# A change to a kernel

A Trainium2 kernel in raw Bass. Each change is traced through the code before it is run; then its result is given, and at the end why.

## The inputs

From the reference program:

~~~python
D_MODEL = 1024
BATCH = 1
SEQ = 512
DEPTH = 2
CHUNK = 64
HEAD_DIM = 64
ATT_HEADS = 6
ATT_WIDTH = ATT_HEADS * HEAD_DIM
ATT_LEFT_CHUNKS = 8
ATT_BAND = (ATT_LEFT_CHUNKS + 1) * CHUNK
REL_CLIP = 128
CONV_WIDTH = D_MODEL // 4
CONV_KERNEL = 31
RET_HEADS = 6
RET_WIDTH = RET_HEADS * HEAD_DIM
D_MIX = ATT_WIDTH + CONV_WIDTH + RET_WIDTH
D_IN = 3 * ATT_WIDTH + 2 * CONV_WIDTH + 4 * RET_WIDTH
SPLITS = (ATT_WIDTH, 2 * ATT_WIDTH, 3 * ATT_WIDTH,
          3 * ATT_WIDTH + 2 * CONV_WIDTH,
          3 * ATT_WIDTH + 2 * CONV_WIDTH + RET_WIDTH,
          3 * ATT_WIDTH + 2 * CONV_WIDTH + 2 * RET_WIDTH,
          3 * ATT_WIDTH + 2 * CONV_WIDTH + 3 * RET_WIDTH)
D_FF = 4 * D_MODEL
ROPE_BASE = 10000.0
EPS = 1e-6
NEG_INF = -1e30
DEPTH_2 = 1
ATTN_PATTERNS = ((128, 1), (512, 4), (2048, 16))
N_PATTERNS = 3
HEADS_PER_PATTERN = 4
N_ATTN_HEADS = N_PATTERNS * HEADS_PER_PATTERN
ATTN_WIDTH = N_ATTN_HEADS * HEAD_DIM
Q_BLOCK = 128
REL_BUCKETS = 32
def setup_inputs(seed=0):
    out = dict(first_inputs(seed))
    for name, value in second_inputs(seed + 1).items():
        if name != "x":
            out[name + "_2"] = value
    return out
def setup_inputs(seed=0):
    import zlib
    import numpy as np
    out = dict(_drawn_inputs(seed))
    spreads = {}
    factors = {'norm_mlp_pre': 3.026,
     'norm_mlp_post': 3.213,
     'conv_ln_g': 3.414,
     'conv_ln_b': 3.704,
     'ffn1_norm_2': 8.0,
     'mix_norm_2': 8.0,
     'ssm_a_re_2': 64.0,
     'ssm_a_im_2': 58.008,
     'ssm_log_dt_2': 64.0,
     'ssm_b_re_2': 64.0,
     'ssm_b_im_2': 64.0,
     'ssm_c_re_2': 64.0,
     'ssm_c_im_2': 64.0,
     'rel_table_2': 2.776,
     'mem_norm_2': 8.0,
     'ffn2_norm_2': 24.754,
     'final_norm_2': 8.006}
    for name, (base, spread) in spreads.items():
        noise = np.random.default_rng([zlib.crc32(name.encode()), seed]).standard_normal(out[name].shape)
        drawn = base * np.exp(spread * noise) if base else spread * noise
        out[name] = __import__('jax').numpy.asarray(drawn.astype(out[name].dtype))
    for name, factor in factors.items():
        out[name] = (out[name] * factor).astype(out[name].dtype)
    return out
~~~

## The kernel

This version passes the check below. Parts that the changes do not touch are left out, as marked.

~~~python
from contextlib import ExitStack
import concourse.bass as bass
import numpy as np
from concourse import mybir
F32 = mybir.dt.float32
F32R = mybir.dt.float32r
I32 = mybir.dt.int32
ALU = mybir.AluOpType
ACT = mybir.ActivationFunctionType
AX_X = mybir.AxisListType.X
P = 128
SEQ = 512
TOKT = SEQ // P
DM = 1024
KD = DM // P
DEPTH = 2
# ... lines 17 to 19 left out
RET_HEADS = 6
# ... lines 21 to 51 left out
WSIZE = KD * WCOLS
# ... lines 53 to 58 left out
def number(*parts):
# ... lines 60 to 64 left out
    units = 0
    groups = []
    for n, b in enumerate(pieces):
        b.n, b.slot = n, n % 2
        b.tiles = b.w // P if b.kind == "feat" else (MEMT if b.src == "w_kv" else TOKT)
        b.u0 = units
# ... lines 71 to 81 left out
        b.t0 = sum(groups[:b.g])
# ... lines 83 to 89 left out
class Turn:
# ... lines 91 to 94 left out
    def loads(self, n):
        return (n // 2 + 1) * 16 + self.i * (self.dn * 8)
# ... lines 97 to 100 left out
ONCE = Turn()
# ... lines 102 to 128 left out
def third_pieces():
    out, start = [], {}
    def ffn(name):
# ... lines 132 to 136 left out
        for j in range(DM // WCOLS):
# ... lines 138 to 155 left out
    for g, narrow in ((1, False), (2, True), (0, True)):
        start[f"gate{g}"] = len(out)
        for c in range(0, DM, WCOLS):
            out.append(Piece(0, col + g * DM + c, WCOLS, KD, "feat", "w_in2", narrow=narrow))
    start["glu"] = len(out)
    for c in range(0, DM, WCOLS):
        out.append(Piece(0, DM + c, WCOLS, 4, "feat", "w_glu"))
        out.append(Piece(0, c, WCOLS, 4, "feat", "w_glu"))
    start["attn_up"] = len(out)
    for c in range(0, DM, WCOLS):
        out.append(Piece(0, c, WCOLS, 2, "feat", "w_attn_up"))
    start["xattn_up"] = len(out)
    for c in range(0, DM, WCOLS):
        out.append(Piece(0, c, WCOLS, 4, "feat", "w_xattn_up"))
    start["w_out2"] = len(out)
    for c in range(0, DM, WCOLS):
# ... lines 172 to 174 left out
def build(nc, ins, outs):
    A = ins
    third_part, AT2 = third_pieces()
    plan = number(*(layer_pieces() for _ in range(DEPTH)), third_part)
    n1 = (len(plan) - len(third_part)) // DEPTH
    plan2 = plan[DEPTH * n1:]
    with ExitStack() as ctx:
# ... lines 182 to 186 left out
        w_raw = at("w_raw", [P, 2, WSIZE], F32, 0)
        w_hi = at("w_hi", [P, 2, WSIZE], F32R, 16)
        w_lo = at("w_lo", [P, 2, WSIZE], F32R, 32)
        x_sb = at("x_sb", [P, KD, SEQ], F32, 48)
# ... lines 191 to 193 left out
        OZ = FZ + 88
        out_sb = at("out_sb", [P, KD, SEQ], F32, OZ)
        CZ = OZ + 16
# ... lines 197 to 200 left out
        rs = at("rs", [P, SEQ], F32, CZ + 2)
# ... lines 202 to 230 left out
        probs_t = out_sb[:, 5:7, :]
        conv_rs = out_sb[:, 7, :]
# ... lines 233 to 236 left out
        sq_f = at("sq_f", [P, KD, SEQ], F32, FZ + 64)
# ... lines 238 to 241 left out
        o_ps = ctx.enter_context(nc.psum_tensor("mixed", [P, SEQ], F32))
        ret_ring = [bank[2], bank[3], s_ps[0], s_ps[1]]
        ret_bank = [bank[0], bank[1], o_ps]
        consts_in, more_consts_in, eps_made = sem("consts_in"), sem("more_consts_in"), sem("eps_made")
        first_par_in = sem("first_par_in")
        x_in = [sem(f"x_in{k}") for k in range(KD // 2)]
        names = ["w_in0", "w_in1", "w_rounded", "w_rest", "units", "g_free", "par_in", "tab_in", "squares", "conv_inv", "ret_spread", "sq_added",
                 "norm_sum", "norm_root", "norm_turned", "norm_inv", "norm_spread", "normed", "norm_hi", "h_ready", "x_done", "dve_own",
                 "centred", "maxed", "taps", "ln_mean", "ln_sq_s", "ln_var", "ln_root", "ret_inv", "ret_scaled", "ret_gated", "ln_done", "rot_ps", "rot_cos", "rot_done",
                 "score_ps", "ring_read", "rg_gate", "exped", "inverted", "scaled", "turned_ps", "turned", "mixed_ps", "att_out",
                 "ret_ps", "ret_sc_s", "ret_mix", "ret_out", "f_sq", "f_hi_s", "f_ready", "act_own", "rs_ready", "pool_r", "cg_sig", "silu", "silu_r"]
        S = {n: sem(n) for n in names}
        w_in_s = [S["w_in0"], S["w_in1"]]
        def view(buf, b):
            return buf[:, b.slot, 0:b.kt * b.w].rearrange("p (k c) -> p k c", k=b.kt)
        def load_block(sp, b, t=ONCE):
            if b.n >= 2:
                sp.wait_ge(S["w_rounded"], t.n(b.n - 1))
                sp.wait_ge(S["w_rest"], t.n(b.n - 1))
            size = b.kt * b.w
            sp.dma_start(w_raw[:, b.slot, 0:size], A["w"][t.n(b.n), :, 0:size]).then_inc(w_in_s[b.slot], 16)
        def piece_of(n, t):
            if isinstance(t.i, int):
                n, t = t.n(n), ONCE
            return (plan[n], t) if n < len(plan) else (None, t)
        def round_block(act, n, t=ONCE):
            b, t = piece_of(n, t)
            if b is None:
                return
            act.wait_ge(w_in_s[b.slot], t.loads(b.n))
            if b.n >= 2:
                act.wait_ge(S["units"], t.u(plan[b.n - 2].u1))
            size = b.kt * b.w
            act.activation(w_hi[:, b.slot, 0:size], w_raw[:, b.slot, 0:size], ACT.Copy).then_inc(S["w_rounded"], 1)
        def rest_block(dve, n, t=ONCE):
            b, t = piece_of(n, t)
            if b is None:
                return
            dve.wait_ge(S["w_rounded"], t.n(b.n + 1))
            size = b.kt * b.w
            dve.tensor_tensor(w_lo[:, b.slot, 0:size], w_raw[:, b.slot, 0:size],
                              w_hi[:, b.slot, 0:size].bitcast(F32), ALU.subtract).then_inc(S["w_rest"], 1)
        def product(pe, b, hi, lo, t=ONCE, ready=None, k0=None, width=SEQ, tokens=None, between=None, halfway=None, tile_ready=None, each=None):
            tokens = tokens or (lambda m: lambda a: a[:, m * P:(m + 1) * P])
            pe.wait_ge(S["w_rest"], t.n(b.n + 1))
            k0 = b.k0 if k0 is None else k0
            wh, wl = view(w_hi, b), view(w_lo, b)
            for m in range(b.tiles):
                if b.first and b.need[m]:
                    pe.wait_ge(S["g_free"], t.t(b.need[m]))
                for k in range(b.kt):
                    if ready is not None and m == 0:
                        pe.wait_ge(S["h_ready"], ready + k + 1)
# ... lines 295 to 313 left out
                mm.then_inc(S["units"], 1)
# ... lines 315 to 320 left out
        def partial(pe, b, hi, lo, ks, ready=None):
            if ks[0] == 0:
                pe.wait_ge(S["w_rest"], b.n + 1)
            wh, wl = view(w_hi, b), view(w_lo, b)
            for k in ks:
                if ready is not None:
                    pe.wait_ge(S["h_ready"], ready + k + 1)
                for m in range(b.tiles):
# ... lines 329 to 335 left out
                    if k == b.kt - 1:
                        mm.then_inc(S["units"], 1)
# ... lines 338 to 341 left out
        def norm_squares(act, i, src, sq, wait=None, tiles=range(KD)):
            for k in tiles:
                if wait is not None:
                    act.wait_ge(wait[0], wait[1] + k + 1)
                act.activation(sq[:, k, :], src[:, k, :], ACT.Square).then_inc(S["squares"], 1)
        def norm_add(pe, i, sq, k, n=SEQ):
            pe.wait_ge(S["squares"], KD * (i - 1) + k + 1)
            mm = pe.matmul(o_ps[:, 0:n], ones[:], sq[:, k, :], start=k == 0, stop=k == KD - 1)
            if k == KD - 1:
                mm.then_inc(S["norm_sum"], 1)
        MEM_NORM = 2 + 4 * DEPTH
        def added_by(i):
            return (KD - 3) * (i if i < MEM_NORM else i - 1)
        def squares_added(pool, i, sq):
            base = added_by(i) - (KD - 3)
            for k in range(1, KD - 2):
                pool.wait_ge(S["squares"], KD * (i - 1) + k + 1)
                if k > 1:
                    pool.wait_ge(S["sq_added"], base + k - 1)
                pool.tensor_tensor(sq[:, 0, :], sq[:, 0, :], sq[:, k, :], ALU.add).then_inc(S["sq_added"], 1)
        def norm_of_added(pe, i, sq):
            added_total(pe, i, sq)
            norm_turn(pe, i)
            norm_spread(pe, i)
        def added_total(pe, i, sq):
            pe.wait_ge(S["sq_added"], added_by(i))
            pe.matmul(o_ps[:], ones[:], sq[:, 0, :], start=True, stop=False)
            for k in (KD - 2, KD - 1):
                norm_add(pe, i, sq, k)
        def norm_turn(pe, i, n=SEQ):
            pe.wait_ge(S["norm_root"], i)
            for q in range(n // P):
                mm = pe.matmul(o_ps[:, q:q + 1], rs[0:1, P * q:P * q + P], ones[0:1, 0:1], start=True, stop=True)
            mm.then_inc(S["norm_turned"], 1)
        def norm_spread(pe, i, n=SEQ):
            pe.wait_ge(S["norm_inv"], i)
            for q in range(n // P):
                mm = pe.matmul(t_ps[:, P * q:P * q + P], inverse[:, q:q + 1].broadcast_to([P, P]), ident[:],
                               start=True, stop=True)
            mm.then_inc(S["norm_spread"], 1)
        def norm_rooted(act, i, n=SEQ):
            act.wait_ge(S["norm_sum"], i)
            act.activation(rs[0:1, 0:n], o_ps[0:1, 0:n], ACT.Sqrt, scale=1.0 / DM,
                           bias=eps_c[0:1, 0:1]).then_inc(S["norm_root"], 1)
        def norm_inverse(dve, i, n=SEQ):
            dve.wait_ge(S["norm_turned"], i)
            dve.reciprocal(inverse[:, 0:n // P], o_ps[:, 0:n // P]).then_inc(S["norm_inv"], 1)
        def norm_scale(dve, i, k, src, dst, gain, n=SEQ):
            if i and k == 0:
                dve.wait_ge(S["norm_spread"], i)
            dve.scalar_tensor_tensor(out=dst[:, k, :], in0=src[:, k, :], scalar=gain[:, k:k + 1], in1=t_ps[:, 0:n],
                                     op0=ALU.mult, op1=ALU.mult).then_inc(S["normed"], 1)
        def split_hi(act, j, src, wait_sem, wait_base, hi=h_hi):
            for k in range(KD):
                act.wait_ge(wait_sem, wait_base + k + 1)
                act.activation(hi[:, k, :], src[:, k, :], ACT.Copy).then_inc(S["norm_hi"], 1)
        def pre_norm_dve(dve, i, j, gain, n=SEQ, src=x_sb, tmp=out_sb, hi=h_hi, lo=h_lo, inverse_done=False):
            if i and not inverse_done:
                norm_inverse(dve, i, n)
            for k in range(KD + 1):
                if k < KD:
                    norm_scale(dve, i, k, src, tmp, gain, n)
                if k:
                    dve.wait_ge(S["norm_hi"], KD * j + k)
                    dve.tensor_tensor(lo[:, k - 1, :], tmp[:, k - 1, :], hi[:, k - 1, :].bitcast(F32),
                                      ALU.subtract).then_inc(S["h_ready"], 1)
        def raw_hi(act, k, gain):
            act.activation(h_hi[:, k, :], x_sb[:, k, :], ACT.Copy, scale=gain[:, k:k + 1]).then_inc(S["norm_hi"], 1)
        def raw_rest(dve, j, k, gain):
            dve.wait_ge(S["norm_hi"], KD * j + k + 1)
            dve.scalar_tensor_tensor(out=h_lo[:, k, :], in0=x_sb[:, k, :], scalar=gain[:, k:k + 1],
                                     in1=h_hi[:, k, :].bitcast(F32), op0=ALU.mult,
                                     op1=ALU.subtract).then_inc(S["h_ready"], 1)
        def post_norm_dve(dve, i, gain, normed, j, next_gain):
            norm_inverse(dve, i)
            for k in range(KD):
                norm_scale(dve, i, k, out_sb, out_sb, gain)
                if k:
                    raw_rest(dve, j, k - 1, next_gain)
                dve.wait_ge(S["normed"], normed + k + 1)
                dve.tensor_tensor(x_sb[:, k, :], x_sb[:, k, :], out_sb[:, k, :], ALU.add).then_inc(S["x_done"], 1)
            raw_rest(dve, j, KD - 1, next_gain)
        def split_x(act, i, sq, gain, wait, tiles=range(KD)):
            for k in tiles:
                act.wait_ge(wait[0], wait[1] + k + 1)
                raw_hi(act, k, gain)
                act.activation(sq[:, k, :], x_sb[:, k, :], ACT.Square).then_inc(S["squares"], 1)
        OPENING = [(q, k) for k in range(5) for q in range(2)] + [
            (0, 5), (0, 6), (0, 7), "sum", (1, 5), "turn", (1, 6), "spread", (1, 7)]
        FIRST_OPENING = [(0, k) for k in range(6)] + [
            (1, 0), (1, 1), (0, 6), (0, 7), "sum", (1, 2), (1, 3), (1, 4), "turn", (1, 5), (1, 6), "spread", (1, 7)]
        def opening(pe, pair, i, sq, ready, order=OPENING):
            waited = 0
            for at in order:
                if at == "sum":
                    added_total(pe, i, sq)
# ... lines 438 to 441 left out
                else:
                    b, k = pair[at[0]], at[1]
                    if k == 0:
                        pe.wait_ge(S["w_rest"], b.n + 1)
# ... lines 446 to 448 left out
                    wh, wl = view(w_hi, b), view(w_lo, b)
                    for m in range(b.tiles):
# ... lines 451 to 457 left out
                        if k == KD - 1:
                            mm.then_inc(S["units"], 1)
        def open_act(act, i, b):
            round_block(act, b.n + 2)
            norm_rooted(act, i)
            act.wait_ge(S["norm_spread"], i)
            act.activation(rs[:], t_ps[:], ACT.Copy).then_inc(S["rs_ready"], 1)
        def open_dve(dve, i, b):
            norm_inverse(dve, i)
            rest_block(dve, b.n + 2)
# ... lines 468 to 474 left out
        W_OUT = 14
        UP = [18, 34]
        DOWN = [26, 42]
        PAIRS = RET_HEADS // 2
# ... lines 479 to 489 left out
        slot0 = {b.i: sum(slots_of(c) for c in plan[SOFT_AT:b.i]) for b in plan[SOFT_AT:N_IN]}
        N_SLOT = sum(slots_of(c) for c in plan[SOFT_AT:N_IN])
# ... lines 492 to 498 left out
        PER_LAYER = dict(
# ... lines 500 to 503 left out
            ret_ps=TOKT * RET_HEADS, ret_sc_s=TOKT * RET_HEADS, ret_mix=TOKT * RET_HEADS, ret_out=PAIRS, f_sq=32,
            f_hi_s=32, f_ready=32, act_own=2, x_done=2 * KD, tab_in=64, h_ready=3 * KD, norm_hi=3 * KD, normed=2 * KD,
            rs_ready=2, pool_r=15, cg_sig=2)
        def counts(lay):
            return lambda name, v: lay * PER_LAYER[name] + v
        def begin_sync(sp):
            x_rows = A["x"].rearrange("(k p) t -> p k t", p=P)
            def load_x(k):
                sp.dma_start(x_sb[:, k:k + 2, :], x_rows[:, k:k + 2, :]).then_inc(x_in[k // 2], 16)
            sp.dma_start(pars[0][:, 0:100], A["par1"][0]).then_inc(first_par_in, 16)
            load_block(sp, plan[0])
# ... lines 515 to 519 left out
            load_block(sp, plan[1])
# ... lines 521 to 527 left out
        def begin_gpsimd(pool):
            squares_added(pool, 1, out_sb)
        def begin_scalar(act):
            gain = layer_gains(0)["mix_pre"]
            act.wait_ge(eps_made, 2)
            round_block(act, 0)
            act.wait_ge(first_par_in, 16)
            for k in range(KD):
                act.wait_ge(x_in[k // 2], 16)
                raw_hi(act, k, gain)
                act.activation(out_sb[:, k, :], x_sb[:, k, :], ACT.Square).then_inc(S["squares"], 1)
                if k == 5:
                    round_block(act, 1)
# ... lines 541 to 563 left out
        def layer_tensor(pe, lay):
# ... lines 565 to 610 left out
            def attend(i):
                if i == 0:
                    pe.wait_ge(S["g_free"], plan1[6].t0 + TOKT)
                    pe.wait_ge(S["pool_r"], cnt("pool_r", 6))
                if i < N_ATT:
                    scores(i)
                if i in rot_at:
                    pe.wait_ge(S["pool_r"], cnt("pool_r", 7 + rot_at[i]))
# ... lines 619 to 642 left out
            def ret_scores(s):
                h, j = rsteps[s]
                r = slice(HD * (h % 2), HD * (h % 2) + HD)
                if s == 0:
                    pe.wait_ge(S["g_free"], plan1[N_IN].t0)
# ... lines 648 to 650 left out
                if s >= 4:
                    pe.wait_ge(S["ret_sc_s"], cnt("ret_sc_s", s - 3))
                pe.matmul(ret_ring[s % 4][:, 0:SEQ - P * j], rqk[r, 3 + h // 2, P * j:P * j + P],
                          rqk[r, h // 2, P * j:SEQ], start=True, stop=True).then_inc(S["ret_ps"], 1)
            def ret_mixed(s):
                h, j = rsteps[s]
                pe.wait_ge(S["ret_sc_s"], cnt("ret_sc_s", s + 1))
# ... lines 658 to 660 left out
                pe.matmul(ret_bank[h // 2][r, P * j:SEQ], rv[:, j, HD * h:HD * h + HD], ret_sc(h, j),
                          start=j == 0, stop=j == TOKT - 1).then_inc(S["ret_mix"], 1)
            def pair_mean(j):
                pe.wait_ge(S["ret_out"], cnt("ret_out", j))
# ... lines 665 to 706 left out
            pe.wait_ge(S["ret_out"], cnt("ret_out", PAIRS - 1))
# ... lines 708 to 738 left out
                                    tile_ready=(S["f_ready"], cnt("f_ready", 0)) if b.i < DOWN[0] + 2 else None)
# ... lines 740 to 742 left out
                            tile_ready=(S["f_ready"], cnt("f_ready", 16)) if i == 0 and b.i < DOWN[1] + 2 else None)
            norm_of_added(pe, N0 + 3, sq_f)
        def layer_gpsimd(pool, lay):
# ... lines 746 to 748 left out
            def by_root(b, tiles):
                for m in range(b.tiles):
                    pool.wait_ge(S["g_free"], b.t0 + m + 1)
                    pool.tensor_tensor(tiles[m], tiles[m], rs[:], ALU.mult).then_inc(S["pool_r"], 1)
            pool.wait_ge(S["rs_ready"], cnt("rs_ready", 1))
# ... lines 754 to 770 left out
            squares_added(pool, N0 + 1, sq_f)
            squares_added(pool, N0 + 2, out_sb)
            squares_added(pool, N0 + 3, sq_f)
            squares_added(pool, N0 + 4, sq_f)
        def layer_scalar(act, lay):
# ... lines 776 to 778 left out
            plan1 = plan[lay * n1:(lay + 1) * n1]
# ... lines 780 to 783 left out
            def evacuate(b, dst):
                for m in range(b.tiles):
                    act.wait_ge(S["units"], b.u0 + (m + 1 if b.kind == "feat" else m // 2 * 2 + 2))
                    if b.kind == "feat":
                        act.activation(dst(m), tile_of(b, m), ACT.Copy).then_inc(S["g_free"], 1)
                    else:
                        act.activation(dst(m), tile_of(b, m), ACT.Copy, scale=inverse[:, m:m + 1]).then_inc(S["g_free"], 1)
            def layer_norm_sq(j):
                _, tiles, width = LN[j]
                before = sum(len(LN[q][1]) for q in range(j))
                for q, m in enumerate(tiles):
                    act.wait_ge(S["centred"], cnt("centred", before + q + 1))
                    act.activation(sq_tile(m), out_sb[:, m, :], ACT.Square).then_inc(S["ln_sq_s"], 1)
            def layer_norm_root(j):
                act.wait_ge(S["ln_var"], cnt("ln_var", j + 1))
                to, src = (pair_root, t_ps[:, 0:2 * TOKT]) if j else (conv_rs, t_ps[:])
                act.activation(to, src, ACT.Sqrt, scale=1.0 / LN[j][2],
                               bias=eps_c[:, 0:1]).then_inc(S["ln_root"], 1)
            def evacuate_one(b, m, dst):
                act.wait_ge(S["units"], b.u0 + (m + 1 if b.kind == "feat" else m // 2 * 2 + 2))
                if b.kind == "feat":
                    act.activation(dst, tile_of(b, m), ACT.Copy).then_inc(S["g_free"], 1)
                else:
                    act.activation(dst, tile_of(b, m), ACT.Copy, scale=inverse[:, m:m + 1]).then_inc(S["g_free"], 1)
            def softmax(i):
# ... lines 809 to 814 left out
                if 2 <= i <= N_ATT + 1:
# ... lines 816 to 820 left out
                    act.activation(probs_t[:, p % 2, 0:P * (q + 1)], t_ps[:, 0:P * (q + 1)],
                                   ACT.Copy).then_inc(S["turned"], 1)
                if i >= 3 and (i - 2) % (2 * TOKT) == 0:
                    pair = (i - 2) // (2 * TOKT)
                    act.wait_ge(S["mixed_ps"], cnt("mixed_ps", 2 * TOKT * pair))
                    act.activation(out_sb[:, pair - 1, :], o_ps[:], ACT.Copy).then_inc(S["att_out"], 1)
            round_block(act, plan1[1].n + 2)
            for m in range(2):
                act.wait_ge(S["g_free"], plan1[1].t0 + m + 1)
                act.activation(cg[:, m, :], cg[:, m, :], ACT.Sigmoid).then_inc(S["cg_sig"], 1)
            for b in plan1[2:N_IN]:
# ... lines 832 to 852 left out
                if b.i + 2 < W_OUT:
                    round_block(act, b.n + 2)
# ... lines 855 to 858 left out
            for q in range(2):
                act.wait_ge(S["ln_done"], cnt("ln_done", q + 1))
                act.activation(out_sb[:, 3 + q, :], out_sb[:, 3 + q, :], ACT.Silu, scale=ln_g[:, q:q + 1],
                               bias=ln_b[:, q:q + 1]).then_inc(S["act_own"], 1)
            act.wait_ge(S["pool_r"], cnt("pool_r", 15))
            for q in range(PAIRS):
                act.activation(rg[:, q, :], rg[:, q, :], ACT.Silu).then_inc(S["rg_gate"], 1)
            def split_mixed(k):
                act.activation(h_hi[:, k, :], out_sb[:, k, :], ACT.Copy).then_inc(S["norm_hi"], 1)
            act.wait_ge(S["act_own"], cnt("act_own", 2))
            act.wait_ge(S["att_out"], cnt("att_out", 3))
            for p in range(PAIRS):
                act.wait_ge(S["ret_mix"], cnt("ret_mix", 2 * TOKT * (p + 1)))
                act.activation(out_sb[:, 5 + p, :], ret_bank[p][:], ACT.Copy).then_inc(S["ret_out"], 1)
# ... lines 873 to 878 left out
                layer_norm_sq(1 + p)
                layer_norm_root(1 + p)
                if p < 2:
                    round_block(act, plan1[W_OUT + p].n)
            act.wait_ge(S["ret_scaled"], cnt("ret_scaled", PAIRS))
            split_mixed(7)
            for b in plan1[W_OUT:W_OUT + 4]:
                for m in range(2):
                    k = 2 * (b.i - W_OUT) + m
                    act.wait_ge(S["units"], b.u0 + m + 1)
                    act.activation(sq_f[:, k, :], tile_of(b, m), ACT.Square).then_inc(S["squares"], 1)
                    act.activation(out_sb[:, k, :], tile_of(b, m), ACT.Copy).then_inc(S["g_free"], 1)
                round_block(act, b.n + 2)
            norm_rooted(act, N0 + 1)
            split_x(act, N0 + 2, out_sb, gains["mlp_pre"], (S["x_done"], cnt("x_done", 0)))
            open_act(act, N0 + 2, plan1[UP[0]])
            def squared(b, i, t, half):
                j = b.i - UP[half]
                for m in range(2):
                    act.wait_ge(S["g_free"], t.t(b.t0 + m + 1))
                    act.activation(tt[:, 2 * j + m, :], tt[:, 2 * j + m, :], ACT.Square).then_inc(S["f_sq"], 1)
                for m in range(2):
                    act.wait_ge(S["f_sq"], cnt("f_sq", 16 * half + i * 4 + (2 * j + m + 1)))
                    act.activation(f_hi[:, i * 4 + (2 * j + m), :], tt[:, 2 * j + m, :],
                                   ACT.Copy).then_inc(S["f_hi_s"], 1)
            first, second = plan1[UP[0]:UP[0] + 2]
            squared(first, 0, ONCE, 0)
            squared(second, 0, ONCE, 0)
            round_block(act, second.n + 2)
            with act.Fori(1, 4) as i:
                t = Turn(i, dn=2, du=4, dt=4)
                for b in plan1[UP[0]:UP[0] + 2]:
                    squared(b, i, t, 0)
                    round_block(act, b.n + 2, t)
            act.wait_ge(S["g_free"], plan1[DOWN[0]].t0)
            with act.Fori(0, 2) as i:
                t = Turn(i, dn=4, du=8, dt=4)
                for b in plan1[DOWN[0]:DOWN[0] + 4]:
                    if b.last:
                        for m in range(2):
                            act.wait_ge(S["units"], t.u(b.u0 + m + 1))
                            act.activation(out_sb[:, i * 4 + (b.i - DOWN[0]) // 2 * 2 + m, :],
                                           tile_of(b, m), ACT.Copy).then_inc(S["g_free"], 1)
                    round_block(act, b.n + 2, t)
            with act.Fori(0, 4) as i:
                t = Turn(i, dn=2, du=4, dt=4)
                for b in plan1[UP[1]:UP[1] + 2]:
                    squared(b, i, t, 1)
                    round_block(act, b.n + 2, t)
            last_down = plan1[DOWN[1]].t0
            for b in plan1[DOWN[1]:DOWN[1] + 8]:
                round_block(act, b.n + 2)
                k = (b.i - DOWN[1]) // 2 * 2 - 2
                if not b.last and k >= 0:
                    norm_squares(act, N0 + 3, out_sb, sq_f, wait=(S["g_free"], last_down), tiles=(k, k + 1))
            norm_squares(act, N0 + 3, out_sb, sq_f, wait=(S["g_free"], last_down), tiles=(KD - 2, KD - 1))
            norm_rooted(act, N0 + 3)
            split_x(act, N0 + 4, sq_f, next_gain, (S["x_done"], cnt("x_done", KD)))
        def layer_vector(dve, lay, step):
            cnt = counts(lay)
            N0 = 1 + 4 * lay
            J0 = 3 * lay
            plan1 = plan[lay * n1:(lay + 1) * n1]
            gains = layer_gains(lay)
            conv_w, conv_b = conv_of(lay)
            next_gain = layer_gains(lay + 1)["mix_pre"] if lay + 1 < DEPTH else par2[:, 0:8]
            open_dve(dve, N0, plan1[0])
            dve.wait_ge(S["rs_ready"], cnt("rs_ready", 1))
            for b, dst in ((plan1[0], ca[:, :, PAD:PAD + SEQ]), (plan1[1], cg)):
                for m in range(2):
                    dve.wait_ge(S["units"], b.u0 + m + 1)
                    dve.tensor_tensor(dst[:, m, :], tile_of(b, m), rs[:], ALU.mult).then_inc(S["g_free"], 1)
            def tap(t):
                q, j = t % 2, t // 2
                acc = out_sb[:, 3 + q, :]
                if j == 0:
                    ins = dve.tensor_scalar(acc, ca[:, q, 0:SEQ], conv_w[:, q, 0:1], conv_b[:, q:q + 1],
                                            ALU.mult, ALU.add)
                else:
                    dve.wait_ge(S["taps"], cnt("taps", t - 1))
                    ins = dve.scalar_tensor_tensor(out=acc, in0=ca[:, q, j:j + SEQ],
                                                   scalar=conv_w[:, q, j:j + 1], in1=acc,
                                                   op0=ALU.mult, op1=ALU.add)
                ins.then_inc(S["taps"], 1)
            def rotary(j):
# ... lines 964 to 971 left out
                dve.tensor_tensor(rqk[:, j, :], rot_a[:, 0, :], rot_a[:, 1, :],
                                  ALU.add).then_inc(S["rot_done"], 1)
            def centre(j):
                _, tiles, width = LN[j]
                dve.wait_ge(S["ln_mean"], cnt("ln_mean", j + 1))
                for m in tiles:
                    dve.scalar_tensor_tensor(out=out_sb[:, m, :], in0=t_ps[:], scalar=-1.0 / width,
                                             in1=out_sb[:, m, :], op0=ALU.mult,
                                             op1=ALU.add).then_inc(S["centred"], 1)
# ... lines 981 to 987 left out
            def pair_scale(j):
                tile = out_sb[:, 4 + j, :]
# ... lines 990 to 993 left out
            def attend(i):
                p = i - 1
                if i < N_ATT:
# ... lines 997 to 1003 left out
                    dve.scalar_tensor_tensor(out=row, in0=s_ps[ring % 2][:, 0:size], scalar=HD ** -0.5,
                                             in1=bias_t[:, h, SEQ - size:SEQ], op0=ALU.mult,
                                             op1=ALU.add).then_inc(S["ring_read"], 1)
# ... lines 1007 to 1021 left out
            for b in plan1[1:N_IN]:
# ... lines 1023 to 1029 left out
                if b.i + 2 < W_OUT:
                    rest_block(dve, b.n + 2)
                at_slot = b.i - TAP_FIRST
                if at_slot == 0:
                    for j in range(2):
                        step(dve.memset(ca[:, j, 0:PAD], 0.0))
                    for q in range(2):
                        dve.wait_ge(S["cg_sig"], cnt("cg_sig", q + 1))
# ... lines 1038 to 1046 left out
            def rest_mixed(k):
                dve.wait_ge(S["norm_hi"], cnt("norm_hi", KD + k + 1))
                dve.tensor_tensor(h_lo[:, k, :], out_sb[:, k, :], h_hi[:, k, :].bitcast(F32),
                                  ALU.subtract).then_inc(S["h_ready"], 1)
            for s, (h, j) in enumerate(rsteps):
                size = SEQ - P * j
                if h == 4 and j == 0:
                    dve.wait_ge(S["ret_mix"], cnt("ret_mix", 2 * TOKT))
                dve.wait_ge(S["ret_ps"], cnt("ret_ps", s + 1))
                dve.scalar_tensor_tensor(out=ret_sc(h, j), in0=ret_ring[s % 4][:, 0:size], scalar=HD ** -0.5,
                                         in1=decay_t[:, h, 0:size], op0=ALU.mult,
                                         op1=ALU.mult).then_inc(S["ret_sc_s"], 1)
# ... lines 1059 to 1071 left out
                if s == 21:
                    rest_block(dve, plan1[W_OUT].n)
                if s == 23:
                    rest_mixed(2)
                    pair_invert(2)
                    rest_block(dve, plan1[W_OUT + 1].n)
            rest_mixed(3)
            rest_mixed(4)
            pair_scale(2)
            rest_mixed(5)
            centre(3)
            rest_mixed(6)
            pair_invert(3)
            pair_scale(3)
            rest_mixed(7)
            for b in plan1[W_OUT:W_OUT + 4]:
                rest_block(dve, b.n + 2)
            post_norm_dve(dve, N0 + 1, gains["mix_post"], cnt("normed", 0), J0 + 2, gains["mlp_pre"])
            open_dve(dve, N0 + 2, plan1[UP[0]])
            dve.wait_ge(S["rs_ready"], cnt("rs_ready", 2))
            def activated(b, i, t, half):
                j = b.i - UP[half]
                dve.wait_ge(S["g_free"], t.t(b.t0))
                for m in range(2):
                    dve.wait_ge(S["units"], t.u(b.u0 + m + 1))
                    dve.scalar_tensor_tensor(out=tt[:, 2 * j + m, :], in0=tile_of(b, m), scalar=0.0, in1=rs[:],
                                             op0=ALU.max, op1=ALU.mult).then_inc(S["g_free"], 1)
                for m in range(2):
                    at_tile = i * 4 + (2 * j + m)
                    dve.wait_ge(S["f_hi_s"], cnt("f_hi_s", 16 * half + i * 4 + (2 * j + m + 1)))
                    dve.tensor_tensor(f_lo[:, at_tile, :], tt[:, 2 * j + m, :],
                                      f_hi[:, at_tile, :].bitcast(F32), ALU.subtract).then_inc(S["f_ready"], 1)
            first, second = plan1[UP[0]:UP[0] + 2]
            activated(first, 0, ONCE, 0)
            activated(second, 0, ONCE, 0)
            rest_block(dve, second.n + 2)
            with dve.Fori(1, 4) as i:
                t = Turn(i, dn=2, du=4, dt=4)
                for b in plan1[UP[0]:UP[0] + 2]:
                    activated(b, i, t, 0)
                    rest_block(dve, b.n + 2, t)
            with dve.Fori(0, 2) as i:
                for b in plan1[DOWN[0]:DOWN[0] + 4]:
                    rest_block(dve, b.n + 2, Turn(i, dn=4, du=8, dt=4))
            with dve.Fori(0, 4) as i:
                t = Turn(i, dn=2, du=4, dt=4)
                for b in plan1[UP[1]:UP[1] + 2]:
                    activated(b, i, t, 1)
                    rest_block(dve, b.n + 2, t)
            for b in plan1[DOWN[1]:DOWN[1] + 8]:
                if b.last:
                    for m in range(2):
                        k = (b.i - DOWN[1]) // 2 * 2 + m
                        dve.wait_ge(S["units"], b.u0 + m + 1)
                        dve.tensor_tensor(out_sb[:, k, :], out_sb[:, k, :], tile_of(b, m),
                                          ALU.add).then_inc(S["g_free"], 1)
                rest_block(dve, b.n + 2)
            post_norm_dve(dve, N0 + 3, gains["mlp_post"], cnt("normed", KD), J0 + 3, next_gain)
        g_hi = at("g_hi", [P, F2T, SEQ], F32R, FZ)
        g_lo = at("g_lo", [P, F2T, SEQ], F32R, FZ + 44)
        swi = at("swi", [P, 8, SEQ], F32, OZ)
        mk = at("mk", [P, XH, MEM], F32, FZ)
        mv = at("mv", [P, MEMT, SSM_W], F32, FZ + 4)
        u_sb = at("u_sb", [P, 4, SEQ], F32, FZ + 8)
        xq = at("xq", [P, XH, SEQ], F32, FZ + 16)
        q2 = at("q2", [P, 6, SEQ], F32, FZ + 24)
        k2 = at("k2", [P, 6, SEQ], F32, FZ + 36)
        v2 = at("v2", [P, TOKT, A2], F32, FZ + 48)
# ... lines 1140 to 1164 left out
        mix2_bank = [o_ps, bank[2]]
# ... lines 1166 to 1175 left out
        keep1 = [rs[:], spare_bc[:]]
        keep2 = [rs[:], spare_x[:, 0, :], spare_x[:, 1, :], spare_end[:]]
        glu_b_t, glu_a_t = [rs[:], spare_end[:]], [spare_x[:, 0, :], spare_x[:, 1, :]]
# ... lines 1179 to 1239 left out
        def third_sync(sp):
# ... lines 1241 to 1250 left out
            sp.wait_ge(S["units"], plan2[AT2["mk"]].u0)
# ... lines 1252 to 1255 left out
            sp.wait_ge(S["g_free"], plan2[AT2["mk"]].t0)
            sp.dma_start(x_kept, x_sb[:]).then_inc(S["x_kept_s"], 16)
            def keep(b, m):
# ... lines 1259 to 1261 left out
                sp.wait_ge(S["g_free"], b.t0 + m + 1)
# ... lines 1263 to 1276 left out
            for b in plan2[AT2["gate0"] + 3:AT2["ffn2_up"]]:
# ... lines 1278 to 1289 left out
                if b.i == AT2["xattn_up"] + 1:
                    sp.wait_ge(S["x_kept_s"], 16)
                    sp.wait_ge(S["glu_mul"], 2 * KD)
                    sp.dma_start(x_sb[:], x_kept).then_inc(S["x_back"], 16)
            load_loop(AT2["ffn2_up"], 11, 2)
            load_loop(AT2["ffn2_down"], 4, 4)
            for k in range(0, KD, 2):
                sp.wait_ge(S["final_s"], k + 2)
                sp.dma_start(outs[0].rearrange("(k p) t -> p k t", p=P)[:, k:k + 2],
                             out_sb[:, k:k + 2, :]).then_inc(S["stored"], 16)
            sp.wait_ge(S["stored"], KD // 2 * 16)
        def third_tensor(pe):
# ... lines 1302 to 1356 left out
            pe.wait_ge(S["g_free"], plan2[AT2["q"]].t0)
# ... lines 1358 to 1405 left out
            def mix_x(n):
                h, i = xsteps[n]
                pe.wait_ge(S["s2_turn"], n + 1)
                if i == 0:
                    if h == 0:
                        pe.wait_ge(S["y_read"], 4)
                    elif h == 1:
                        pe.wait_ge(S["g_free"], plan2[AT2["gate2"]].t0)
# ... lines 1414 to 1472 left out
        def third_gpsimd(pool):
            cnt = counts(DEPTH)
            N0 = 1 + 4 * DEPTH
            def silu_by_root(base):
                with pool.Fori(0, 11) as i:
                    for m in range(2):
                        pool.wait_ge(S["silu"], base + i * 2 + (m + 1))
                        pool.tensor_tensor(swi[:, m, :], swi[:, m, :], rs[:], ALU.mult).then_inc(S["silu_r"], 1)
            silu_by_root(0)
            pool.wait_ge(S["units"], plan2[AT2["ffn1_down"]].u0)
            pool.dma_start(mem_sb[:], A["mem"].rearrange("(k p) t -> p k t", p=P)).then_inc(S["mem_in"], 16)
            squares_added(pool, N0 + 2, x2_sq)
            pool.wait_ge(S["units"], plan2[AT2["mk"]].u0)
# ... lines 1486 to 1501 left out
            def whole_turns(s):
# ... lines 1503 to 1505 left out
                pool.tensor_scalar(to, time_t[:], sp_[:, 9, s:s + 1], MAGIC, ALU.mult,
                                   ALU.add).then_inc(S["turns_a"], 1)
                pool.wait_ge(S["turns_a"], s + 1)
                pool.tensor_scalar(to, to, MAGIC, None, ALU.subtract).then_inc(S["turns_s"], 1)
# ... lines 1510 to 1539 left out
            for h in range(SLOTS):
                to, m = pv[:, h % 2], mb[:, h % 2]
                pool.wait_ge(S["lowest"], h + 1)
                for g in range(PATTERNS):
                    pool.tensor_tensor(m[:, g, :], low[:], m[:, g, :], ALU.subtract).then_inc(S["low_s"], 1)
# ... lines 1545 to 1554 left out
        def third_scalar(act):
# ... lines 1556 to 1558 left out
            def evacuate(b, dst, func=ACT.Copy, scale=1.0, width=SEQ, m0=0):
                for m in range(b.tiles):
                    act.wait_ge(S["units"], b.u0 + (m + 1 if b.kind == "feat" else m // 2 * 2 + 2))
                    act.activation(dst(m), tile_of(b, m, width), func, scale=scale).then_inc(S["g_free"], 1)
            def ffn(name, i0):
                up, down = AT2[name + "_up"], AT2[name + "_down"]
                summed = plan2[down].t0
                def gate(b, i, t):
                    for m in range(2):
                        act.wait_ge(S["g_free"], t.t(b.t0 + m + 1))
                        act.activation(swi[:, m, :], swi[:, m, :], ACT.Silu).then_inc(S["silu"], 1)
                def round_gated(b, i, t):
                    for m in range(2):
                        act.wait_ge(S["g_free"], t.t(b.t0 + m + 1))
                        act.activation(g_hi[:, i * 2 + m, :], swi[:, 2 + m, :], ACT.Copy).then_inc(S["g2_hi"], 1)
# ... lines 1574 to 1584 left out
                def down_pair(i):
                    for q in range(2):
                        for b in plan2[down + 4 * q:down + 4 * q + 4]:
# ... lines 1588 to 1590 left out
                            if name == "ffn2" and b.i == down + 4 * q + 1 and k >= 0:
                                norm_squares(act, N0 + 4, x_sb, out_sb, wait=(S["g_free"], summed), tiles=(k, k + 1))
                            if name == "ffn1" and b.i == down + 4 * q + 1 and k >= 0:
                                act.wait_ge(S["h_ready"], cnt("h_ready", 2 * KD))
                                norm_squares(act, N0 + 2, x_sb, x2_sq, wait=(S["g_free"], summed), tiles=(k, k + 1))
# ... lines 1596 to 1605 left out
            norm_squares(act, N0 + 2, x_sb, x2_sq, wait=(S["g_free"], plan2[AT2["ffn1_down"]].t0), tiles=(KD - 2, KD - 1))
            norm_rooted(act, N0 + 2)
            act.wait_ge(S["g_free"], plan2[AT2["mk"]].t0)
# ... lines 1609 to 1628 left out
            def waves(s):
# ... lines 1630 to 1635 left out
                act.activation(sin, sin, ACT.Sin, scale=BELOW_2PI).then_inc(S["trig_s"], 1)
                act.activation(cos, cos, ACT.Sin, scale=-BELOW_2PI, bias=quarter[:, 0:1]).then_inc(S["trig_s"], 1)
            def copy_b(s):
# ... lines 1639 to 1641 left out
                act.activation(b_turned[:, s % 2, :], t_ps[:, 0:2 * P], ACT.Copy).then_inc(S["bt_s"], 1)
# ... lines 1643 to 1645 left out
            for b in plan2[AT2["q"]:AT2["gate2"]]:
                for m in range(b.tiles):
# ... lines 1648 to 1650 left out
                    act.wait_ge(S["units"], b.u0 + (m + 1 if b.kind == "feat" else m // 2 * 2 + 2))
# ... lines 1652 to 1668 left out
                    act.activation(dst, src, ACT.Copy).then_inc(S["g_free"], 1)
# ... lines 1670 to 1674 left out
            def copy_turned(n):
# ... lines 1676 to 1679 left out
                act.activation(row2_t[:, n % 2, 0:size], t_ps[:, 0:size], ACT.Copy).then_inc(S["s2_turn"], 1)
            def copy_mixed(hg):
# ... lines 1682 to 1686 left out
                for dst, src in ((pv, mix2_bank[hg % 2]), (mb, bank[3])):
# ... lines 1688 to 1690 left out
                    act.activation(d, s_, ACT.Copy).then_inc(S["s2_out"], 1)
# ... lines 1692 to 1696 left out
            def softmax2(n):
# ... lines 1698 to 1711 left out
                if left == 0 and 1 <= group <= XH:
                    h = group - 1
                    act.wait_ge(S["s2_mix"], TOKT * (h + 1))
                    act.activation(yx[:, h, :], mix2_bank[h % 2][:], ACT.Copy).then_inc(S["yx_s"], 1)
# ... lines 1716 to 1720 left out
                if YS_AT <= n < YS_AT + 4:
                    act.wait_ge(S["s2_mix"], NX)
                    act.activation(ys_hi[:, n - YS_AT, :], u_sb[:, n - YS_AT, :],
                                   ACT.Copy).then_inc(S["ys_hi_s"], 1)
            for b in plan2[AT2["gate2"]:AT2["glu"]]:
                for m in range(2):
# ... lines 1727 to 1730 left out
                    act.wait_ge(S["units"], b.u0 + m + 1)
# ... lines 1732 to 1742 left out
                    act.activation(dst, tile_of(b, m), ACT.Copy).then_inc(S["g_free"], 1)
# ... lines 1744 to 1751 left out
            for b in plan2[AT2["glu"]:AT2["attn_up"]]:
                p, j = divmod(b.i - AT2["glu"], 2)
                for m in range(2):
                    act.wait_ge(S["units"], b.u0 + m + 1)
# ... lines 1756 to 1759 left out
                    act.activation(dst, tile_of(b, m), func).then_inc(S["g_free"], 1)
                round_block(act, b.n + 2)
                if p == 0 and j == 1:
                    weights_of(SLOTS - 1)
                    act.wait_ge(S["g_free"], plan2[AT2["glu"] + 1].t0)
                    for tile in glu_b_t + total:
                        act.activation(tile, tile, ACT.Sigmoid).then_inc(S["sig"], 1)
                if p == 1 and j == 1:
                    act.wait_ge(S["s2_mix"], N_ALL)
                    act.wait_ge(S["yx_s"], XH)
                    for k in range(4):
                        act.activation(yx_hi[:, k, :], yx[:, k, :], ACT.Copy).then_inc(S["y_hi_s"], 1)
# ... lines 1772 to 1775 left out
                if p == 3 and j == 1:
                    act.wait_ge(S["ya_s"], SLOTS)
                    for k in range(2):
                        act.activation(ya_hi[:, k, :], ya[:, k, :], ACT.Copy).then_inc(S["y_hi_s"], 1)
# ... lines 1780 to 1785 left out
            for b in plan2[AT2["xattn_up"]:AT2["w_out2"]]:
                round_block(act, b.n + 2)
                for m in range(2):
                    t = 2 * (b.i - AT2["xattn_up"]) + m
                    act.wait_ge(S["merged"], t + 1)
                    act.activation(mg_hi[:, t, :], total[t], ACT.Copy).then_inc(S["mg_hi_s"], 1)
# ... lines 1792 to 1796 left out
            norm_squares(act, N0 + 4, x_sb, out_sb, wait=(S["g_free"], plan2[AT2["ffn2_down"]].t0), tiles=(KD - 2, KD - 1))
            norm_rooted(act, N0 + 4)
        def third_vector(dve, step):
# ... lines 1800 to 1802 left out
            def ffn(name, g_base, i0):
                up, down = AT2[name + "_up"], AT2[name + "_down"]
                def by_root(b, i, t):
                    dve.wait_ge(S["g_free"], t.t(b.t0))
                    for m in range(2):
                        dve.wait_ge(S["units"], t.u(b.u0 + m + 1))
                        dve.tensor_tensor(swi[:, m, :], tile_of(b, m), rs[:], ALU.mult).then_inc(S["g_free"], 1)
# ... lines 1810 to 1813 left out
                        dve.tensor_tensor(swi[:, 2 + m, :], tile_of(b, m), swi[:, m, :], ALU.mult).then_inc(S["g_free"], 1)
# ... lines 1815 to 2064 left out
                dve.tensor_tensor(gate[t], gate[t], tile_of(b, m), ALU.mult).then_inc(S["g_free"], 1)
# ... lines 2066 to 2093 left out
                    dve.tensor_tensor(x_sb[:, k, :], x_sb[:, k, :], tile_of(b, m), ALU.add).then_inc(S["g_free"], 1)
# ... lines 2095 to 2186 left out
def laid_out(a):
    plan = layer_pieces()
# ... lines 2189 to 2233 left out
~~~

## The check

Each version is built for the chip and then run in the instruction-level simulator with its race detector on. The run must end, and the outputs must be finite and agree with the reference within bounds. A version can fail by a data race, a semaphore race, a deadlock, NaN or inf, wrong values, a read of memory that it has not written, or a refusal by the build. The simulator fills memory that was never written with NaN and refuses most reads of bytes that still belong to an earlier tile. The race detector takes semaphore waits and drains, with what follows from them, as order. Queue order serves between TensorE's matmuls and transposes, except in the row-tile case below; on another engine it does not order a compute instruction's write after an earlier compute instruction's read, whatever the distance. It also counts as data races, when nothing orders them, two engines on one PSUM bank and 32-partition quadrant, reads included; two matmuls from different row tiles of one tiling mode into one bank and quadrant; and two Pool instructions in which different Q7 cores both read or both write the same 16 partitions, the cores being counted from each operand's start partition. A wait on an engine's compute instruction covers its earlier compute instructions. Most reads of SBUF or PSUM bytes last written under another tensor's name are refused, padding included.

## Change 1, to the kernel above

~~~diff
--- before.py
+++ after.py
@@ -381,7 +381,7 @@
             mm.then_inc(S["norm_spread"], 1)
         def norm_rooted(act, i, n=SEQ):
             act.wait_ge(S["norm_sum"], i)
-            act.activation(rs[0:1, 0:n], o_ps[0:1, 0:n], ACT.Sqrt, scale=1.0 / DM,
+            act.activation(rs[0:1, 0:n], o_ps[0:1, 0:n], ACT.Abs_reciprocal_sqrt, scale=1.0 / DM,
                            bias=eps_c[0:1, 0:1]).then_inc(S["norm_root"], 1)
         def norm_inverse(dve, i, n=SEQ):
             dve.wait_ge(S["norm_turned"], i)
~~~

### Trace

1. The diff has one hunk, in `norm_rooted`. The function `ACT.Sqrt` becomes `ACT.Abs_reciprocal_sqrt`. The output `rs[0:1, 0:n]`, the input `o_ps[0:1, 0:n]`, the scale 1/1024, the bias `eps_c[0:1, 0:1]`, the wait on `norm_sum` and the increment of `norm_root` stay as they were.

2. Does ordering change? The instruction still runs on ScalarE after `act.wait_ge(S["norm_sum"], i)`, reads the same row of `o_ps` and writes the same row of `rs`. `norm_turn` still waits with `pe.wait_ge(S["norm_root"], i)`. Bytes, bank and counts are identical, so no new race, deadlock or unwritten read comes from this line.

3. Is the operand form legal? PSUM input, fp32 SBUF output, immediate scale and a one-partition bias pointer are what ScalarE takes. The Trainium skill warns about accuracy for `Rsqrt` and `Reciprocal` and does not name this function. Whether the builder accepts it is not shown; a refusal remains a small possibility. Table loads are inserted by the build, so the neighbouring `Sqrt` in `layer_norm_root` is not left without its set.

4. What arithmetic follows? Write r = sqrt(mean(x²)+eps). Before the change `rs` row 0 held r. `norm_turn` multiplies 128-token pieces by `ones[0:1, 0:1]` and puts them in four columns of `o_ps`. `norm_inverse` then runs `dve.reciprocal(inverse[:, 0:n // P], o_ps[:, 0:n // P])`, giving 1/r. After the change the row holds 1/r, and the same reciprocal gives r. No compensating hunk removes that reciprocal. `norm_spread` carries r into `t_ps`, and `open_act` copies it to `rs` by `act.activation(rs[:], t_ps[:], ACT.Copy)`. Every normalisation through this helper therefore multiplies by r instead of dividing by it: wrong by a factor r².

5. Could r be 1 throughout, so that nothing is noticed? For the first norm that depends on the drawn `x`, which is not printed. `post_norm_dve` scales a projection output by its own r and adds it to `x_sb`, so the residual takes a term of order r²·gain. Nothing pins r at 1, and the mismatch stands. The remaining question is whether the values stay finite.

6. Magnitudes, assuming unit-scale `x` and projections that roughly keep scale (the base draws are not printed). Layer 0 MLP: gain factor 3.026 gives an up projection near 3. `activated` takes `max` with 0 and multiplies by `rs`; `squared` applies `ACT.Square`, so the hidden values are near 9 and the down output is near 10. The post norm should yield about 3.2; it now yields about 10·10·3.2, roughly 300. The residual enters layer 1 at a few hundred.

7. Layer 1: the opening norm multiplies x by r, giving about 1e5 where about 1 was meant. Attention values scale likewise, and the mixer output near 1e5 becomes near 1e10 after its post norm. The MLP then sees x·r·3, about 3e20, and its square is about 1e41, beyond the fp32 limit of 3.4e38. `f_hi` would copy inf, and `f_lo` would take `tt` minus `f_hi`, inf − inf, which is NaN.

8. What if the draws are smaller and layer 1 survives? The third part has `ffn1_norm_2` and `mix_norm_2` multiplied by 8 and `ffn2_norm_2` by 24.754. With x near 2, ffn1 sees about 8·4 = 32, and its gate times value product is several hundred. The mix norm then yields about 500·500·8 = 2e6. A residual near 1e6 gives ffn2 about 2.5e13, whose product is about 1e27. `norm_squares` at `N0 + 4` squares that to 1e54, which is inf. The reciprocal root of inf is 0, and the reciprocal of 0 is inf. Overflow is reached by a second route.

9. Could values shrink instead? If r stayed well below 1 at each norm, multiplication would damp the stream and the run would end finite but wrong. The enlarged gains and the quadratic MLP speak against that, though the undisplayed bases leave it open.

10. Weighing: synchronisation is untouched, and the inverted normalisation is certain on every schedule. Repeated multiplication by r with squared activations grows faster than exponentially over two layers and the third part, so overflow with inf and NaN is the leading forecast. Finite wrong values come second, and a refusal of the function third.

Verdict before the run: it produces NaN or inf (chance of passing: 2 in 100).

### Result

The version produced NaN or inf.

~~~text
NonfiniteError: dt.float32@out_sb_55_set+2560:[[4096, 128], [1, 512]]_acted has 65536 nonfinite elements, 100%
~~~

## Trying a fix

Step 4 found the fault: `dve.reciprocal` in `norm_inverse` inverts a value that is already inverted. In the message, offset 2560 is `out_sb` tile 5, and all its 128 × 512 = 65536 elements are nonfinite after an activation. `norm_inverse` must only move the value into `inverse`.

~~~diff
--- before.py
+++ after.py
@@ -386,5 +386,5 @@
         def norm_inverse(dve, i, n=SEQ):
             dve.wait_ge(S["norm_turned"], i)
-            dve.reciprocal(inverse[:, 0:n // P], o_ps[:, 0:n // P]).then_inc(S["norm_inv"], 1)
+            dve.tensor_copy(inverse[:, 0:n // P], o_ps[:, 0:n // P]).then_inc(S["norm_inv"], 1)
         def norm_scale(dve, i, k, src, dst, gain, n=SEQ):
             if i and k == 0:
~~~

ScalarE now supplies the inverse root and VectorE copies it, so `norm_spread` again carries 1/r. The copy keeps the engine, operands, wait and increment, so ordering and counts stay the same. The risks are a norm in left-out lines that bypasses `norm_inverse`, and the accuracy of `Abs_reciprocal_sqrt` through the large gains. Neither looks likely to break the bounds, so a pass is expected. Chance of passing: 88 in 100.

The patched version passed the check.

The run shows that, with the copy in `norm_inverse`, the outputs agree with the reference within the bounds, so no norm in left-out lines spoils them; the check does not compare each norm by itself. The patched version was not run on a chip. The patch cures the fault, adds no order and gives up no part of the change. The one edit was tested alone. The run does not show how accurate `Abs_reciprocal_sqrt` is by itself, nor which activation gave the message.

## Why change 1 failed

The rule comes from the code: exactly one of `norm_rooted` and `norm_inverse` may invert. Before the change `ACT.Sqrt` left r in `rs`, and `dve.reciprocal` made the single inversion. `norm_spread` and `open_act` only carry the value on, so nothing later could correct it. A chip computes the same inverted norm, so its results would be wrong too, with overflow depending on the same magnitudes (not run).

The trace in hindsight. Step 4 decided it: root, then reciprocal, with the reciprocal left in place. The patched version bears it out: with the reciprocal replaced by a copy and the new function kept, the outputs agree. The sums recount correctly: 10·10·3.2 = 320, 1e10·1e10·3 = 3e20, squared 9e40, 500·500·8 = 2e6.

The overflow sites do not match the report. Step 7's "The MLP then sees x·r·3, about 3e20" would show in `tt`, and step 8's final `norm_squares` would write tile 0 of `out_sb` first; the message names tile 5 of `out_sb`. Both rested on guessed draws and left out retention's q·k·v product, which has no softmax and takes each excess factor three times. The copy of `ret_bank[p]` to `out_sb[:, 5 + p, :]` at p = 0 puts that product in tile 5, though at step 7's 1e5 it would reach only about 1e15, so the real values must be larger if the overflow began with it.

The results settle step 3's doubt (the build accepted the function) and step 9's (values did not stay finite). No second fault showed.

To carry over. When an activation function is swapped for its reciprocal form, follow the result to its consumer and look for a reciprocal that was not removed. When forecasting where overflow shows first, include products without a softmax, such as retention's q·k·v.
